# A change to a kernel

A Trainium2 kernel in raw Bass. Each change is traced through the code before it is run; then its result is given, and at the end why.

## The inputs

From the reference program:

~~~python
D_MODEL = 2048
BATCH = 1
SEQ = 256
DEPTH = 1
HEAD_DIM = 64
A_HEADS = 16
A_KV_HEADS = 4
A_WINDOW = 128
A_BLOCK = 128
B_HEADS = 8
B_BLOCK = 256
B_TOPK = 3
B_QCHUNK = 32
C_HEADS = 8
C_LATENT = 128
IDX_HEADS = 8
IDX_DIM = 32
C_TOPK_MAX = 256
C_QCHUNK = 128
REL_BUCKETS = 32
REL_MAX_DIST = 2048
N_ATTN_HEADS = A_HEADS + B_HEADS + C_HEADS
PEER_HEADS = 8
PEER_KEYS = 128
PEER_N = PEER_KEYS * PEER_KEYS
PEER_QDIM = 256
PEER_TOPK = 16
PEER_TCHUNK = 128
EPS = 1e-6
NEG = -1e30
IN_SPLITS = (A_HEADS * HEAD_DIM, A_KV_HEADS * HEAD_DIM, A_KV_HEADS * HEAD_DIM,
             B_HEADS * HEAD_DIM, B_HEADS * HEAD_DIM, B_HEADS * HEAD_DIM,
             C_HEADS * HEAD_DIM, C_LATENT, IDX_HEADS * IDX_DIM, IDX_DIM, IDX_HEADS,
             D_MODEL, D_MODEL, D_MODEL)
IN_COLS = sum(IN_SPLITS)
kernel_name = "hybrid_gated_swa_moba_dsa_peer"
_drawn_inputs = setup_inputs
def setup_inputs(seed: int = 0) -> dict:
    key = jax.random.key(seed)
    ks = jax.random.split(key, 18)
    def nrm(k, shape, scale):
        return jax.random.normal(k, shape, jnp.float32) * scale
    L = DEPTH
    return {
        "x": nrm(ks[0], (BATCH, SEQ, D_MODEL), 1.0),
        "rel_bias": nrm(ks[1], (REL_BUCKETS, N_ATTN_HEADS), 0.5),
        "g_mix": 1.0 + nrm(ks[2], (L, D_MODEL), 0.02),
        "w_in": nrm(ks[3], (L, D_MODEL, IN_COLS), D_MODEL ** -0.5),
        "a_sinks": nrm(ks[4], (L, A_HEADS), 0.5),
        "c_lat_gain": 1.0 + nrm(ks[5], (L, C_LATENT), 0.02),
        "c_w_uk": nrm(ks[6], (L, C_LATENT, C_HEADS, HEAD_DIM), C_LATENT ** -0.5),
        "c_w_uv": nrm(ks[7], (L, C_LATENT, C_HEADS, HEAD_DIM), C_LATENT ** -0.5),
        "w_br_a": nrm(ks[8], (L, A_HEADS * HEAD_DIM, D_MODEL), (A_HEADS * HEAD_DIM) ** -0.5),
        "w_br_b": nrm(ks[9], (L, B_HEADS * HEAD_DIM, D_MODEL), (B_HEADS * HEAD_DIM) ** -0.5),
        "w_br_c": nrm(ks[10], (L, C_HEADS * HEAD_DIM, D_MODEL), (C_HEADS * HEAD_DIM) ** -0.5),
        "w_out": nrm(ks[11], (L, D_MODEL, D_MODEL), D_MODEL ** -0.5),
        "g_ffn": 1.0 + nrm(ks[12], (L, D_MODEL), 0.02),
        "peer_w_q": nrm(ks[13], (L, D_MODEL, PEER_HEADS * PEER_QDIM), D_MODEL ** -0.5),
        "peer_sub_keys": nrm(ks[14], (L, PEER_HEADS, 2, PEER_KEYS, PEER_QDIM // 2), (PEER_QDIM // 2) ** -0.5),
        "peer_u": nrm(ks[15], (L, PEER_N, D_MODEL), D_MODEL ** -0.5),
        "peer_v": nrm(ks[16], (L, PEER_N, D_MODEL), 0.25),
        "g_final": 1.0 + nrm(ks[17], (D_MODEL,), 0.02),
    }
def setup_inputs(seed=0):
    import zlib
    import numpy as np
    out = dict(_drawn_inputs(seed))
    spreads = {}
    factors = {'a_sinks': 23.462, 'c_lat_gain': 5.347, 'g_ffn': 10.319, 'g_final': 7.969}
    for name, (base, spread) in spreads.items():
        noise = np.random.default_rng([zlib.crc32(name.encode()), seed]).standard_normal(out[name].shape)
        drawn = base * np.exp(spread * noise) if base else spread * noise
        out[name] = __import__('jax').numpy.asarray(drawn.astype(out[name].dtype))
    for name, factor in factors.items():
        out[name] = (out[name] * factor).astype(out[name].dtype)
    return out
~~~

## The kernel

This version passes the check below. Parts that the changes do not touch are left out, as marked.

~~~python
import math
from contextlib import ExitStack
import numpy as np
import concourse.bass as bass
from concourse import mybir
F32 = mybir.dt.float32
FR = mybir.dt.float32r
U32 = mybir.dt.uint32
ALU = mybir.AluOpType
ACT = mybir.ActivationFunctionType
AX = mybir.AxisListType
P = 128
T, D = 256, 2048
NT = T // P
NK = D // P
HD = 64
# ... lines 17 to 21 left out
PH, PKEYS, PTOP = 8, 128, 16
EPS = 1e-6
# ... lines 24 to 38 left out
GB = GA + D
GC = GB + D
NRAW, NHL = 4, 2
# ... lines 42 to 45 left out
WIDE = 512
NWIDE = D // WIDE
# ... lines 48 to 55 left out
PICKS = PH * PTOP
GTOK = 4
GROUPS = P // GTOK
NWQ = 4
ACT_GROUP_AT = {(8, 3): 0, (8, 5): 1, (8, 8): 2, (8, 11): 3, (8, 14): 4, (9, 1): 5, (9, 4): 6, (9, 7): 7, (9, 10): 8, (9, 13): 9,
                (10, 1): 10, (10, 4): 11, (10, 7): 12, (10, 10): 13, (10, 13): 14, (11, 1): 15, (11, 3): 16, (11, 6): 17, (11, 9): 18}
DVE_GROUP_AT = {(9, 6): 0, (9, 11): 1, (10, 1): 2, (10, 6): 3, (10, 11): 4, (10, 15): 5, (11, 0): 6, (11, 1): 7, (11, 5): 8,
                (11, 6): 9, (11, 10): 10, (11, 11): 11, (11, 12): 12}
ACT_GROUPS, DVE_GROUPS = len(ACT_GROUP_AT), len(DVE_GROUP_AT)
W_INC = 48
RING = 4
NU = NT * PH
RING_U = 8
N_EARLY = 12
N_LATE = NU - N_EARLY
# ... lines 71 to 79 stand in the diff
def on_pool(u, k):
    return u >= 2 and k in (2, 7, 12) and (u, k) not in ((2, 2), (7, 12), (11, 12))
def quiet(u, k):
    return on_pool(u, k) or on_pool(u, k - 1) or on_pool(u, k - 2)
def dve_dots(u, k):
    return sum(1 for at in EARLY if at <= (u, k) and not on_pool(*at))
def pool_dots(u, k):
    return sum(1 for at in EARLY if at <= (u, k) and on_pool(*at))
EARLY_DOTS = dve_dots(N_EARLY, 0)
def slot_order():
    freed = sorted(range(len(EARLY)), key=lambda n: n + (4.5 if on_pool(*EARLY[n]) else 0))
    slots = list(range(RING_U))
    for n in range(RING_U, len(EARLY)):
        slots.append(slots[freed[n - RING_U]])
    return freed, slots
FREED, SLOT = slot_order()
def pick_plan():
    plan, done = {}, PICK_STEPS
    for u in range(N_EARLY):
        open_at = [k for k in range(PTOP) if (3 <= k < 10 if u == 0 else not quiet(u, k))]
        count = STEPS_BY_UNIT.get(u, 20)
        for n, k in enumerate(open_at):
# ... lines 102 to 107 left out
def bucket_onehots():
# ... lines 109 to 114 left out
    for n, keep in enumerate([(d >= 0) & (d < A_WINDOW), d >= 0]):
        out[np.where(keep, bucket, BUCKETS), n, np.arange(384)] = 1.0
    return out
def build(nc, x, rel_bias, g_mix, w_in, a_sinks, c_lat_gain, c_w_uk, c_w_uv, w_br_a, w_br_b, w_br_c,
# ... lines 119 to 122 left out
    def at(name, kib, shape, dt=F32):
        return nc.alloc_sbuf_tensor_at(name, shape, dt, offset=base + int(kib * K))
    def sem(name):
        return ctx.enter_context(nc.semaphore(name))
    act_hi = at("act_hi", 0, [P, NK, T], FR)
    act_lo = at("act_lo", 16, [P, NK, T], FR)
    w_hi = at("w_hi", 32, [P, NHL, NK, P], FR)
    w_lo = at("w_lo", 48, [P, NHL, NK, P], FR)
# ... lines 131 to 145 left out
    stat = at("stat", 205.0625, [P, 7, 8])
# ... lines 147 to 149 left out
    xin = at("xin", 96, [P, NT, D])
    junk0 = at("junk0", 112, [P, D])
# ... lines 152 to 168 left out
    mg_hi = at("mg_hi", 160, [P, NK * T], FR)
    mg_lo = at("mg_lo", 176, [P, NK * T], FR)
    mtmp = at("mtmp", 192, [P, 2, 3, T])
    msum = at("msum", 198, [P, NRAW, T])
    x1 = at("x1", 96, [P, NT, D])
    subk = at("subk", 112, [P, 2 * PH, P])
    gffn = at("gffn", 120, [P, D])
    junk = at("junk", 144, [P, D])
    wq_raw = at("wq_raw", 0, [P, NWQ, NK, 2 * P])
    ct = at("ct", 0, [P, NT, PKEYS, P])
    u_ring = at("u_ring", 64, [P, RING_U, D])
    h2 = at("h2", 128, [P, NT, D])
    sc = at("sc", 144, [P, NU * 2 * PKEYS])
    h2T = at("h2T", 160, [P, NK, T])
    ones = at("ones", 160, [P, 2, 2, GTOK, PKEYS])
    ones_d = at("ones_d", 144, [P, 2, 2, GTOK, PKEYS])
    qp_st = at("qp_st", 176, [P, 2, T])
    sc_w = at("sc_w", 178, [P, 2, PKEYS])
    sc_r = at("sc_r", 179, [P, 2, PKEYS])
# ... lines 188 to 198 left out
    tp = at("tp", 202.5, [P, PTOP], U32)
    thl = at("thl", 202.5625, [P, 2, PTOP], U32)
    early_dots = at("early_dots", 186, [P, N_EARLY, PTOP])
    late_dots = at("late_dots", 203.125, [P, 2, PTOP])
    dots = [early_dots[:, u] if u < N_EARLY else late_dots[:, u % 2] for u in range(NU)]
    gel = at("gel", 203.25, [P, 2, PTOP])
    coef = at("coef", 203.375, [P, 2, PTOP])
    tsum = at("tsum", 203.625, [P, NU])
    ntop = at("ntop", 203.6875, [P, 1])
    rsum_u = at("rsum_u", 203.75, [P, 1])
    one_col = at("one_col", 203.875, [P, 1])
    one_root = at("one_root", 205.25, [P, 1])
# ... lines 211 to 226 stand in the diff
    h2p = [ps[:, 4 * (1 - t):4 * (1 - t) + 4, :].rearrange("p a b -> p (a b)") for t in range(NT)]
    bias_dram = nc.dram_tensor("bias_by_distance", (32, 384), F32, kind="Internal")
    onehot_dram = nc.inline_tensor(bucket_onehots(), name="bucket_onehots").ap()
    bias_d = bias_dram.ap()
    x1_d = nc.dram_tensor("x1_kept", (P, NT, D), F32, kind="Internal").ap()
    bias_full = nc.dram_tensor("bias_by_query", (32, P, T), F32, kind="Internal").ap()
    x_in = [sem(f"x_in{t}") for t in range(NT)]
    const_in = sem("const_in")
    sink_in = sem("sink_in")
    uk_in = sem("uk_in")
    raw_in = [sem(f"raw_in{i}") for i in range(NRAW)]
    wq_in = [sem(f"wq_in{i}") for i in range(NWQ)]
    ident_ok = sem("ident_ok")
    pads_ok = sem("pads_ok")
    relx_ok = sem("relx_ok")
    hi_done = sem("hi_done")
# ... lines 243 to 249 stand in the diff
    rt_ok = sem("rt_ok")
    xn_ok = sem("xn_ok")
    pre_pe = sem("pre_pe")
    pre_ev = sem("pre_ev")
    bias_out = sem("bias_out")
    bias_sk = sem("bias_sk")
    xt_pe = sem("xt_pe")
    xt_hi = sem("xt_hi")
    xt_lo = sem("xt_lo")
    cn_ok = sem("cn_ok")
    turn_pe = sem("turn_pe")
    turn_ev = sem("turn_ev")
# ... lines 262 to 311 left out
    row_in = [sem(f"row_in{i}") for i in range(RING)]
    row_ok = sem("row_ok")
    ch_ok = sem("ch_ok")
# ... lines 315 to 335 left out
    v_in = [sem(f"v_in{i}") for i in range(RING)]
    vh_ok = sem("vh_ok")
    vl_ok = sem("vl_ok")
    acc_ok = sem("acc_ok")
    fin_pe = sem("fin_pe")
    res_in = [sem(f"res_in{t}") for t in range(NT)]
    sum_ok = sem("sum_ok")
    fin_in = sem("fin_in")
    o_ok = sem("o_ok")
# ... lines 345 to 352 left out
    u_tab, v_tab = peer_u[0], peer_v[0]
    def span(start, size):
        return slice(start, start + size) if isinstance(start, int) else bass.ds(start, size)
    def wait(eng, s, value):
        if not isinstance(value, int) or value > 0:
            eng.wait_ge(s, value)
    def gate_on(eng, s, value, passed):
        if isinstance(value, int):
            return wait(eng, s, value)
        eng.wait_ge(s, value)
        eng.sem_inc(passed, 1)
    def row_slot(n):
# ... lines 365 to 370 stand in the diff
        if n < LATE_OPS:
            eng.wait_ge(dot_ok, EARLY_DOTS + n + 1)
        else:
            eng.wait_ge(row_ok, n - LATE_OPS + 1)
    def attention_bodies(eng, body):
        for kind, (first, bodies, _) in LOOPS.items():
            start = 0
            if first == 0:
                body(kind, 0, 0)
                start = 1
            with eng.Fori(start, bodies) as i:
                body(kind, i, i + first)
    def peeled(eng, count, body):
        body(0)
        with eng.Fori(1, count) as i:
# ... lines 386 to 392 left out
    def _(sp):
# ... lines 394 to 399 left out
        for n, c in enumerate(FIRST_COLS):
            wait(sp, lo_done, n - NRAW + 1)
            sp.dma_start(raw[:, n % NRAW], w_in_v[:, :, c:c + P]).then_inc(raw_in[n % NRAW], W_INC)
        def body(kind, i, b):
            qcol = LOOPS[kind][2]
            cols = [2 * P * i + qcol, 2 * P * i + (qcol + P)]
            cols += [2 * P * b + (g + P * par) for par in range(2) for g in (GA, GB, GC)]
            for j, c in enumerate(cols):
# ... lines 408 to 423 left out
        sp.dma_start(gffn[:, :], g_ffn.to_broadcast([P, D])).then_inc(x1_in, 16)
# ... lines 425 to 439 left out
        def load_v(n):
            sp.dma_start(v_raw[n % RING][:, :], v_blocks[n]).then_inc(v_in[n % RING], 16)
# ... lines 442 to 449 left out
        for n in range(RING, PKEYS):
            sp.wait_ge(acc_ok, n - RING + 1)
            load_v(n)
            if n == 2 * V_FEW + RING - 1:
                for t in range(NT):
                    sp.dma_start(x1f[t][:, :], x1_d[:, t, :]).then_inc(res_in[t], 16)
            if n == 3 * V_FEW + RING - 1:
                sp.dma_start(gfin[:, :], g_final.rearrange("(a d) -> a d", a=1).to_broadcast([P, D])).then_inc(fin_in, 16)
        for t in range(NT):
            for h in range(2):
                cols = slice(D // 2 * h, D // 2 * (h + 1))
                sp.wait_ge(o_ok, 2 * t + h + 1)
                sp.dma_start(out_v[:, t, cols], outst[t][:, cols]).then_inc(out_in, 16)
        sp.wait_ge(out_in, 16 * 2 * NT)
    @block.gpsimd
    def _(pool):
# ... lines 466 to 471 left out
        def mask_bias(g):
# ... lines 473 to 476 left out
            nc.gpsimd.tensor_tensor(cbias[:, :, 0:T], bias_st[:, g % 2], m1, ALU.add).then_inc(cb_ok, 1)
            nc.gpsimd.tensor_tensor(cbias[:, :, T:3 * P], bias_st[:, g % 2, :, P:T], m0, ALU.add).then_inc(cb_ok, 1)
# ... lines 479 to 497 left out
        def merge(i):
            for j in range(NRAW):
                m = NRAW * i + j
                wait(pool, m_lo, m - NRAW + 1)
                pool.wait_ge(m_mul, m + 1)
                nc.gpsimd.tensor_tensor(mtmp[:, j % 2, 0], mtmp[:, j % 2, 0], mtmp[:, j % 2, 1], ALU.add).then_inc(m_sum, 1)
                pool.wait_ge(m_sum, 2 * m + 1)
                nc.gpsimd.tensor_tensor(msum[:, j], mtmp[:, j % 2, 0], mtmp[:, j % 2, 2], ALU.add).then_inc(m_sum, 1)
# ... lines 506 to 510 left out
        def products(n):
            pool.wait_ge(u_in[SLOT[n]], u_count(n))
            for c in range(NWIDE):
                if c % 2 == 0:
                    pool.wait_ge(dot_ok, dve_dots(*EARLY[n + 1 + c // 2]))
                cols = u_ring[:, SLOT[n], WIDE * c:WIDE * c + WIDE]
                last = nc.gpsimd.tensor_tensor(cols, cols, h2[:, n // (PTOP * PH), WIDE * c:WIDE * c + WIDE], ALU.mult)
            last.then_inc(prod_ok, 1)
        for n, (u, k) in enumerate(EARLY):
            if k == 0:
                pool.wait_ge(idx_ok, u + 1)
            if n == RING:
                pool.wait_ge(x1_out, 16)
            if u < 2:
                wait(pool, dot_ok, n - RING + 1)
# ... lines 526 to 536 left out
        for n in range(2 * LATE_OPS):
# ... lines 538 to 542 left out
            elif n in (14, 15):
                pool.wait_ge(acc_ok, V_FEW)
            else:
                op_done(pool, n - 2 if n < 14 else n - RING)
            gather(row_ring[row_slot(n)][:, :], u_tab if n < LATE_OPS else v_tab, unit, k).then_inc(row_in[row_slot(n)], 16)
    @block.scalar
    def _(act):
# ... lines 550 to 552 left out
        def high(n0, j):
            wait(act, blk_done, n0 + (j - NHL + 1))
            act.wait_ge(raw_in[j % NRAW], landed(n0, j))
            nc.scalar.activation(w_hi[:, j % NHL], raw[:, j % NRAW], ACT.Copy).then_inc(hi_done, 1)
        def root(q, cols):
            act.wait_ge(ve_ok, q + 1)
            nc.scalar.activation(stat[:, q, 4:4 + cols], stat[:, q, 2:2 + cols], ACT.Sqrt).then_inc(rt_ok, 1)
        for t in range(NT):
            act.wait_ge(x_in[t], 16)
            wait(act, ssq_ok, t)
            nc.scalar.activation(junk0[:, :], xin[:, t], ACT.Square, accum_out=stat[:, t, 0:1]).then_inc(ssq_ok, 1)
# ... lines 564 to 577 left out
        def turned(n):
# ... lines 579 to 581 left out
            if n == 0:
                nc.scalar.activation(clat[:, :, :], rows, ACT.Copy).then_inc(turn_ev, 1)
                act.wait_ge(turn_ev, 1)
                for t in range(NT):
                    i = nc.scalar.activation(junk0[:, P * t:P * t + P], clat[:, t], ACT.Square, accum_out=stat[:, 2, t:t + 1])
                i.then_inc(ssq_ok, 1)
# ... lines 588 to 591 left out
        for n in range(N_FIRST):
# ... lines 593 to 596 left out
            if n in TURNED:
                r = TURNED.index(n)
                wait(act, turn_pe, r - 1)
# ... lines 600 to 633 left out
            if 5 <= n < 11:
                unit = n - 5
                act.wait_ge(lg_pe, unit + 1)
                wait(act, lg_use, unit - 1)
                nc.scalar.activation(relu_st[:, unit % 2], ps[:, S_BANK + unit % 2, :], ACT.Relu, scale=IDX_SCALE).then_inc(lg_ev, 1)
        turned(N_FIRST - 1)
        def body(kind, i, b):
# ... lines 641 to 645 left out
            def queries(par):
                act.wait_ge(blk_done, n0 + (par + 1))
                wait(act, s_done, 2 * b + (par - 1))
                nc.scalar.activation(q_st[0:64, par, 0], ps[0:64, J + par, 0:T], ACT.Copy).then_inc(q_ready, 1)
                nc.scalar.activation(q_st[64:P, par, 1], ps[64:P, J + par, 0:T], ACT.Copy).then_inc(evac_done, 1)
            def exps(par):
                act.wait_ge(nm_ok, 2 * b + (par + 1))
                for hh in range(2):
                    for t in range(NT):
                        cols = slice(T, 3 * P) if t == 0 else slice(0, T)
                        ins = nc.scalar.activation(probs[:, par, hh, cols], probs[:, par, hh, cols], ACT.Exp,
                                                   bias=smax[:, par, 1, t, hh:hh + 1], accum_out=rsum[:, par, t, hh:hh + 1])
# ... lines 658 to 660 left out
            def probs_t(par):
                act.wait_ge(pt_done, 2 * b + (par + 1))
                wait(act, pv_done, 2 * b + par)
# ... lines 664 to 706 left out
        for c in range(NWIDE):
# ... lines 708 to 712 left out
            for t in range(NT):
                wait(act, sq_ok, 2 * c + t - 1)
                last = nc.scalar.activation(junk[:, span(WIDE * (2 * (c % 2) + t), WIDE)], x1[:, t, WIDE * c:WIDE * (c + 1)], ACT.Square,
                                            accum_out=part[:, t, c:c + 1])
# ... lines 717 to 730 left out
        def exps_of(u):
# ... lines 732 to 734 left out
            nc.scalar.activation(cw_all[:, span(PTOP * u, PTOP)], ts[:, :], ACT.Exp, bias=ntop[:, 0:1],
                                 accum_out=tsum[:, u:u + 1]).then_inc(ex_ok, 1)
        def scores_of(u):
# ... lines 738 to 741 left out
            wait(act, top_ok, u)
            nc.scalar.activation(sc_w[:, :, :], sc[:, span(2 * PKEYS * u, 2 * PKEYS)].rearrange("p (s k) -> p s k", s=2),
                                 ACT.Copy).then_inc(sw_ok, 1)
        def squared(u):
            act.wait_ge(dot_ok, dve_dots(u, PTOP) if u < N_EARLY else EARLY_DOTS + PTOP * (u - N_EARLY + 1))
            wait(act, sum_dot, pool_dots(u, PTOP) if u < N_EARLY else 0)
            nc.scalar.activation(gel[:, 0], dots[u], ACT.Square, scale=2.0 * math.sqrt(0.044715)).then_inc(sqd_ok, 1)
# ... lines 749 to 755 left out
        for w in range(2):
            act.wait_ge(hq_pe, 3 + w)
            nc.scalar.activation(sc[:, PKEYS * w:PKEYS * w + PKEYS], ps[:, S_BANK + w, 0:PKEYS], ACT.Copy).then_inc(hq_ev, 1)
# ... lines 759 to 762 left out
        for w in range(2 * PH):
            t0 = 1 if w < 2 else 0
            act.wait_ge(blk_done, N_WQ + w + 1)
            wait(act, s2_pe, w - 1)
            nc.scalar.activation(qp_st[:, w % 2, P * t0:T], ps[:, J + w % 2, P * t0:T], ACT.Copy).then_inc(qp_ev, 1)
            act.wait_ge(s2_pe, w + 1)
            nc.scalar.activation(sc_by_tile[:, t0:NT, PKEYS * w:PKEYS * w + PKEYS],
                                 ps[:, S_BANK + w % 2, PKEYS * t0:2 * PKEYS].rearrange("p (t k) -> p t k", t=NT - t0),
# ... lines 771 to 790 left out
        def sum_of(u, k):
            act.wait_ge(prod_ok, pool_dots(u, k))
            slot = u_ring[:, SLOT[PTOP * u + k]]
            nc.scalar.activation(slot, slot, ACT.Copy, scale=0.5, accum_out=early_dots[:, u, k:k + 1]).then_inc(sum_dot, 1)
        def picks_turned(tile):
# ... lines 796 to 798 left out
            else:
                for half in range(2):
                    rows = slice(HD * half, HD * half + HD)
# ... lines 802 to 804 left out
        def matrices(G):
            act.wait_ge(c_pe, G + 1)
            nc.scalar.activation(ct[:, 0, :, GTOK * G:GTOK * G + GTOK], ps[:, 6 + G % 2].rearrange("p (t i) -> p i t", t=GTOK),
                                 ACT.Copy).then_inc(c_ev, 1)
        def dve_group_out(j):
            act.wait_ge(dc_pe, j + 1)
            tok = GTOK * (ACT_GROUPS + j)
            nc.scalar.activation(ct[:, 0, :, tok:tok + GTOK], ps[:, 4 + j % 2].rearrange("p (t i) -> p i t", t=GTOK),
                                 ACT.Copy).then_inc(dc_ev, 1)
        def one_hots(G):
            wait(act, c_pe, G - 1)
# ... lines 816 to 844 left out
                if step == 7 and u > 3:
                    exps_of(u)
                    if u + 1 < NU:
                        scores_of(u + 1)
            if k in (6, 11) and on_pool(c, k - 4):
                sum_of(c, k - 4)
            if (c, k) in ACT_GROUP_AT:
                one_hots(ACT_GROUP_AT[c, k])
            if DVE_GROUP_AT.get((c, k), 0):
                dve_group_out(DVE_GROUP_AT[c, k] - 1)
        matrices(ACT_GROUPS - 1)
        dve_group_out(DVE_GROUPS - 1)
# ... lines 857 to 864 stand in the diff
        tanh_of(N_EARLY - 1)
        picks_turned(1)
        def late_matrices(g):
            act.wait_ge(c_pe, ACT_GROUPS + g + 1)
            for half in range(2):
                tok = HD * half + GTOK * g
                last = nc.scalar.activation(ct[:, 1, :, tok:tok + GTOK], ps[:, 4 + 2 * (g % 2) + half].rearrange("p (t i) -> p i t", t=GTOK), ACT.Copy)
            last.then_inc(c_ev, 1)
        for g in range(LATE_GROUPS):
            late_matrices(g)
        act.wait_ge(c_ev, ACT_GROUPS + LATE_GROUPS)
        act.wait_ge(dc_ev, DVE_GROUPS)
# ... lines 877 to 891 stand in the diff
        def mean_root(q, cols, count, summed=False):
            s = stat[:, q]
            if not summed:
                dve.wait_ge(ssq_ok, SSQ[q])
            nc.vector.tensor_scalar(s[:, 2:2 + cols], s[:, 0:cols], 1.0 / count, EPS, ALU.mult, ALU.add).then_inc(ve_ok, 1)
            dve.wait_ge(rt_ok, q + 1)
            nc.vector.reciprocal(s[:, 6:6 + cols], s[:, 4:4 + cols])
            dve.drain()
            nc.vector.tensor_tensor(s[:, 4:4 + cols], s[:, 6:6 + cols], s[:, 6:6 + cols], ALU.mult)
            dve.drain()
            nc.vector.tensor_tensor(s[:, 4:4 + cols], s[:, 4:4 + cols], s[:, 2:2 + cols], ALU.mult)
            dve.drain()
            nc.vector.tensor_scalar(s[:, 4:4 + cols], s[:, 4:4 + cols], -0.5, 1.5, ALU.mult, ALU.add)
            dve.drain()
            nc.vector.tensor_tensor(s[:, 6:6 + cols], s[:, 6:6 + cols], s[:, 4:4 + cols], ALU.mult)
            dve.drain()
        def low(n0, j):
            dve.wait_ge(hi_done, n0 + (j + 1))
            nc.vector.tensor_tensor(w_lo[:, j % NHL], raw[:, j % NRAW], w_hi[:, j % NHL].bitcast(F32), ALU.subtract).then_inc(lo_done, 1)
# ... lines 911 to 913 left out
        for t in range(NT):
            mean_root(t, 1, D)
            nc.vector.tensor_scalar(xin[:, t], xin[:, t], stat[:, t, 6:7], None, ALU.mult).then_inc(xn_ok, 1)
        low(0, 0)
        for k in range(NK):
            dve.wait_ge(xt_hi, k + 1)
            nc.vector.scalar_tensor_tensor(out=act_lo[:, k], in0=ps[:, 2 + k % 4, 0:T], scalar=gains[:, k:k + 1],
                                           in1=act_hi[:, k].bitcast(F32), op0=ALU.mult, op1=ALU.subtract).then_inc(xt_lo, 1)
        low(0, 1)
        def add_logits(unit):
# ... lines 924 to 926 left out
            for m, h in enumerate(heads):
                src = relu_st[:, unit % 2, width * m:width * m + width]
                if h == 0:
                    last = nc.vector.tensor_scalar(part, src, iw[:, t, h:h + 1], None, ALU.mult)
                else:
                    last = nc.vector.scalar_tensor_tensor(out=part, in0=src, scalar=iw[:, t, h:h + 1], in1=part, op0=ALU.mult, op1=ALU.add)
                if m == len(heads) - 1:
                    last.then_inc(lg_use, 1)
                dve.drain()
        def take8(t):
            part = score[:, 0:T] if t else score[:, T:3 * P]
            nc.vector.max(top8[:, :], part)
            dve.drain()
            nc.vector.match_replace(part, top8[:, :], part, TAKEN)
            dve.drain()
        rounds = [(t, r) for r in range(C_TOPK // 8) for t in range(NT)]
        per_block = {11: rounds[0:3], 12: rounds[3:6], 13: rounds[6:9], 14: rounds[9:12], 15: rounds[12:16]}
        for n in range(N_FIRST):
            if n + 2 <= N_FIRST:
                low(0, n + 2)
            if n == 1:
                mean_root(2, 2, LATENT)
                for t in range(NT):
                    nc.vector.tensor_scalar(clat[:, t], clat[:, t], stat[:, 2, 6 + t:7 + t], None, ALU.mult).then_inc(cn_ok, 1)
# ... lines 951 to 960 left out
        nc.vector.tensor_scalar(dsa_mask[:, :], score[:, :], TAKEN / 2, NEG / SCALE, ALU.is_gt, ALU.mult).then_inc(mask_ok, 1)
        def body(kind, i, b):
            n0 = 8 * b + N_FIRST
            def softmax(par):
# ... lines 965 to 970 left out
                for hh in range(2):
                    for t in range(NT):
                        cols = slice(0, T) if t else slice(T, 3 * P)
                        if kind == "c":
                            bias = cbias[:, hh, cols]
                        else:
                            bias = bias_st[:, par, hh] if t else bias_st[:, par, hh, P:T]
                        last = nc.vector.tensor_tensor_reduce(out=probs[:, par, hh, cols], in0=ps[:, S_BANK + hh, cols], in1=bias,
                                                              scale=SCALE, scalar=TAKEN, op0=ALU.add, op1=ALU.max,
                                                              accum_out=smax[:, par, 0, t, hh:hh + 1])
                last.then_inc(s_read, 1)
                dve.drain()
                if kind == "a":
# ... lines 984 to 986 left out
                    dve.drain()
                last = nc.vector.tensor_scalar(smax[:, par, 1], smax[:, par, 0], -1.0, None, ALU.mult)
                if kind == "a":
                    dve.drain()
                    for t in range(NT):
                        last = nc.vector.tensor_tensor(esink[:, par, t], smax[:, par, 1, t], sinks, ALU.add)
                last.then_inc(nm_ok, 1)
            def outputs(par):
                dve.wait_ge(e_done, 2 * b + (par + 1))
                if kind == "a":
                    nc.vector.tensor_tensor(rsum[:, par], rsum[:, par], esink[:, par], ALU.add)
                    dve.drain()
                nc.vector.reciprocal(rsum[:, par], rsum[:, par])
                dve.drain()
                dve.wait_ge(pv_done, 2 * b + (par + 1))
                wait(dve, ot_done, 2 * b + par)
                nc.vector.tensor_tensor(o_st[:, :, :].rearrange("p t (h d) -> p t h d", h=2),
                                        ps[:, O_BANK, 0:2 * P].rearrange("p (t h d) -> p t h d", t=NT, h=2),
                                        rsum[:, par].unsqueeze(3).to_broadcast([P, NT, 2, HD]), ALU.mult).then_inc(o_done, 1)
# ... lines 1006 to 1019 left out
        for c in range(4):
            dve.wait_ge(y_hi, c + 1)
            nc.vector.tensor_tensor(act_lo[:, 4 * c:4 * c + 4], yT[:, 4 * T * c:4 * T * (c + 1)].rearrange("p (k t) -> p k t", t=T),
                                    act_hi[:, 4 * c:4 * c + 4].bitcast(F32), ALU.subtract).then_inc(y_lo, 1)
        low(N_BR, 1)
        def merge(i):
            for j in range(NRAW):
                m = NRAW * i + j
                dve.wait_ge(blk_done, m + (N_BR + 1))
                wait(dve, m_sum, 2 * m - 2)
                nc.vector.scalar_tensor_tensor(out=mtmp[:, j % 2, 0:2].rearrange("p g t -> p (g t)"), in0=gates[:, span(3 * T * m, 2 * T)],
                                               scalar=1.0, in1=ps[:, J + j % 2, :], op0=ALU.add, op1=ALU.mult)
                nc.vector.scalar_tensor_tensor(out=mtmp[:, j % 2, 2], in0=gates[:, span(3 * T * m + 2 * T, T)], scalar=1.0,
                                               in1=ps[:, S_BANK + j % 2, 0:T], op0=ALU.add, op1=ALU.mult).then_inc(m_mul, 1)
                low(NRAW * i + N_BR, j + 2)
                dve.wait_ge(m_hi, m + 1)
                nc.vector.scalar_tensor_tensor(out=mg_lo[:, span(T * m, T)], in0=msum[:, j], scalar=0.5,
                                               in1=mg_hi[:, span(T * m, T)].bitcast(F32), op0=ALU.mult, op1=ALU.subtract).then_inc(m_lo, 1)
        peeled(dve, NK // NRAW, merge)
        for c in range(NWIDE):
# ... lines 1040 to 1045 left out
            cols = x1[:, :, WIDE * c:WIDE * (c + 1)]
            nc.vector.tensor_tensor(cols, cols, ps[:, 2 * (c % 2):2 * (c % 2) + 2, :], ALU.add).then_inc(x1_ok, 1)
# ... lines 1048 to 1050 left out
        for t in range(NT):
            nc.vector.tensor_reduce(stat[:, 3 + t, 0:1], part[:, t, :], AX.X, ALU.add)
        dve.drain()
        for t in range(NT):
            mean_root(3 + t, 1, D, summed=True)
            nc.vector.scalar_tensor_tensor(out=h2[:, t], in0=x1[:, t], scalar=stat[:, 3 + t, 6:7], in1=gffn[:, :],
                                           op0=ALU.mult, op1=ALU.mult).then_inc(h2_ok, 1)
# ... lines 1058 to 1061 left out
        def pick_step(u, step):
# ... lines 1063 to 1065 left out
            dve.drain()
# ... lines 1067 to 1076 left out
            elif step == 3:
                for s in range(2):
                    nc.vector.max_index(ti[:, s, 8:16], tv[:, s, 8:16], sc_r[:, s])
                wait(dve, ex_ok, u)
                nc.vector.tensor_tensor(cand[:, :, :], tv[:, 0].unsqueeze(2).to_broadcast([P, PTOP, PTOP]),
                                        tv[:, 1].unsqueeze(1).to_broadcast([P, PTOP, PTOP]), ALU.add)
# ... lines 1083 to 1097 left out
            elif step == 10:
                nc.vector.tensor_tensor(pick[:, :, :, :], pick[:, :, :, :], ti[:, :, :].unsqueeze(2).to_broadcast([P, 2, PTOP, PTOP]),
                                        ALU.mult)
            elif step == 11:
                nc.vector.tensor_reduce(key_all[:, :, span(PTOP * u, PTOP)], pick[:, :, :, :], AX.X, ALU.add)
            elif step == 12:
                nc.vector.scalar_tensor_tensor(out=idx_all[:, span(PTOP * u, PTOP)], in0=key_all[:, 0, span(PTOP * u, PTOP)],
                                               scalar=float(PKEYS), in1=key_all[:, 1, span(PTOP * u, PTOP)],
                                               op0=ALU.mult, op1=ALU.add).then_inc(idx_ok, 1)
        def dot(u, k):
            slot = SLOT[PTOP * u + k]
            dve.wait_ge(u_in[slot], u_count(PTOP * u + k))
            nc.vector.tensor_tensor_reduce(out=u_ring[:, slot], in0=u_ring[:, slot], in1=h2p[u // PH], scale=0.5, scalar=0.0,
                                           op0=ALU.mult, op1=ALU.add, accum_out=dots[u][:, k:k + 1]).then_inc(dot_ok, 1)
        def gelu_argument(u):
            par = u % 2
            dve.wait_ge(sqd_ok, u + 1)
            nc.vector.scalar_tensor_tensor(out=gel[:, 0], in0=gel[:, 0], scalar=1.0, in1=dots[u],
                                           op0=ALU.add, op1=ALU.mult).then_inc(arg_ok, 1)
        def coefficients(u):
            par = u % 2
            dve.wait_ge(ex_ok, u + 1)
            nc.vector.reciprocal(rsum_u[:, :], tsum[:, u:u + 1])
            dve.wait_ge(th_ok, u + 1)
            nc.vector.scalar_tensor_tensor(out=coef[:, par], in0=gel[:, 1], scalar=1.0, in1=dots[u], op0=ALU.add, op1=ALU.mult)
            dve.drain()
            w = cw_all[:, span(PTOP * u, PTOP)]
            nc.vector.scalar_tensor_tensor(out=w, in0=w, scalar=rsum_u[:, 0:1], in1=coef[:, par],
                                           op0=ALU.mult, op1=ALU.mult).then_inc(cw_ok, 1)
        def one_hots(keys, rows, tok):
            nc.vector.tensor_tensor(rows, iota_f[:, :].unsqueeze(1).to_broadcast([P, GTOK, P]),
                                    pickT[:, 1, tok:tok + GTOK].unsqueeze(2).to_broadcast([P, GTOK, P]), ALU.is_equal)
            for m in range(GTOK):
                last = nc.vector.tensor_scalar(keys[:, m], iota_f[:, :], pickT[:, 0, tok + m:tok + m + 1],
                                               pickT[:, 2, tok + m:tok + m + 1], ALU.is_equal, ALU.mult)
# ... lines 1133 to 1135 left out
        for c, k in EARLY:
# ... lines 1137 to 1146 left out
            if (c, k) in DVE_GROUP_AT:
                j = DVE_GROUP_AT[c, k]
                dve.wait_ge(pk_ev, 1)
                wait(dve, dc_pe, j - 1)
# ... lines 1151 to 1156 left out
            one_hots(ones[:, 0, g % 2], ones[:, 1, g % 2], GTOK * g).then_inc(late_oh, 1)
        def late_op(n):
            slot, unit, k = row_slot(n), N_EARLY + n // PTOP % N_LATE, n % PTOP
            dve.wait_ge(row_in[slot], 16 * row_count(n))
            if n < LATE_OPS:
                nc.vector.tensor_tensor_reduce(out=row_ring[slot][:, :], in0=row_ring[slot][:, :], in1=h2[:, 1], scale=0.5, scalar=0.0,
                                               op0=ALU.mult, op1=ALU.add, accum_out=dots[unit][:, k:k + 1]).then_inc(dot_ok, 1)
                return
            if n == LATE_OPS:
                dve.wait_ge(res_in[1], 16)
            dve.drain()
            nc.vector.scalar_tensor_tensor(out=x1f[1][:, :], in0=row_ring[slot][:, :], scalar=cw_all[:, PTOP * unit + k:PTOP * unit + k + 1],
# ... lines 1169 to 1177 stand in the diff
            for n in OPS_AT[b - 1] if b else ():
                if n < LATE_OPS and n % PTOP == PTOP - 1:
# ... lines 1180 to 1199 stand in the diff
        w_parts, act_parts, mg_parts = (w_hi, w_lo), (act_hi, act_lo), (mg_hi, mg_lo)
        w_wide = [w[:, :, :, :].rearrange("p s (a b) c -> p s a (b c)", b=WIDE // P) for w in w_parts]
        def by_column(out_ap, slot, k0, k1, waits=None):
            for k in range(k0, k1):
                if waits is not None:
                    waits(k)
                for m, (wp, ap) in enumerate(PRODUCTS):
                    last = nc.tensor.matmul(out_ap, w_parts[wp][:, slot, k], act_parts[ap][:, k],
                                            start=(k == k0 and m == 0), stop=(k == k1 - 1 and m == 2))
            return last
        pe.wait_ge(ident_ok, 2)
        pe.wait_ge(const_in, 16 * 4)
# ... lines 1212 to 1216 left out
        for k in range(NK):
            wait(pe, xt_lo, k - 3)
# ... lines 1219 to 1223 left out
        def logits(unit):
            pe.wait_ge(evac_done, 4)
            wait(pe, lg_ev, unit - 1)
            t, heads, width = (0, range(4 * unit, 4 * unit + 4), P) if unit < 2 else (1, range(2 * unit - 4, 2 * unit - 2), T)
            for m, h in enumerate(heads):
# ... lines 1229 to 1231 left out
        def turn(n):
            r = TURNED.index(n)
            pe.wait_ge(evac_done, n + 1)
            wait(pe, turn_ev, r - 1)
# ... lines 1236 to 1240 left out
        for n in range(N_FIRST):
            pe.wait_ge(lo_done, n + 1)
            wait(pe, evac_done, n - 1)
            bank, slot = ps[:, J + n % 2], n % NHL
# ... lines 1245 to 1272 left out
        def body(kind, i, b):
            n0 = 8 * b + N_FIRST
            def weights(j):
                pe.wait_ge(lo_done, n0 + (j + 1))
                pe.wait_ge(evac_done, n0 + (j - 1))
                by_column(ps[:, J + j % 2, 0:T], j % NHL, 0, NK).then_inc(blk_done, 1)
            def scores(par):
                pe.wait_ge(q_ready, 2 * b + (par + 1))
                pe.wait_ge(evac_done, n0 + (par + 1))
                wait(pe, s_read, 2 * b + par)
# ... lines 1283 to 1287 left out
            def turn_probs(par):
                pe.wait_ge(e_done, 2 * b + (par + 1))
                wait(pe, pt_ev, 2 * b + par)
# ... lines 1291 to 1294 left out
            def values(par):
                pe.wait_ge(pt_ev, 2 * b + (par + 1))
                wait(pe, o_done, 2 * b + par)
# ... lines 1298 to 1304 left out
            def turn_outs(par):
                pe.wait_ge(o_done, 2 * b + (par + 1))
                wait(pe, y_ev, 2 * b + par)
# ... lines 1308 to 1328 left out
        def merge(i):
            for j in range(NRAW):
                pe.wait_ge(lo_done, NRAW * i + (N_BR + j + 1))
                wait(pe, m_mul, NRAW * i + (j - 1))
# ... lines 1333 to 1335 left out
                by_column(ps[:, J + j % 2, 0:T], j % NHL, 0, 8, waits)
                by_column(ps[:, J + j % 2, T:2 * T], j % NHL, 8, 12, waits)
                by_column(ps[:, S_BANK + j % 2, 0:T], j % NHL, 12, NK, waits).then_inc(blk_done, 1)
        peeled(pe, NK // NRAW, merge)
        pe.wait_ge(m_mul, NK)
        for c in range(NWIDE):
            wait(pe, x1_ok, c - 1)
            for j in range(NRAW):
# ... lines 1344 to 1346 left out
                for t in range(NT):
                    for kk in range(NRAW):
                        k = NRAW * j + kk
                        for m, (wp, ap) in enumerate(PRODUCTS):
                            last = nc.tensor.matmul(ps[:, 2 * (c % 2) + t, :], mg_parts[ap][:, T * k + P * t:T * k + P * t + P],
                                                    w_wide[wp][:, j % NHL, kk], start=(k == 0 and m == 0), stop=(k == NK - 1 and m == 2))
# ... lines 1353 to 1360 left out
        def turn_h2(t):
            pe.wait_ge(h2_ok, t + 1)
            for kg in range(4):
                wait(pe, ht_ev, 4 * t + kg - 3)
# ... lines 1365 to 1368 left out
        def query_block(w, cols):
            for k in range(NK):
                last = nc.tensor.matmul(ps[:, J + w % 2, cols], wq_raw[:, w // 2 % NWQ, k, P * (w % 2):P * (w % 2) + P], h2T[:, k, cols], start=(k == 0), stop=(k == NK - 1))
# ... lines 1372 to 1377 left out
        for j in range(2):
            pe.wait_ge(wq_in[0], 16)
            query_block(j, slice(0, P)).then_inc(hq_pe, 1)
# ... lines 1381 to 1385 left out
        for j in range(2):
            query_block(j, slice(P, T)).then_inc(blk_done, 1)
# ... lines 1388 to 1391 left out
        for w in range(2, 2 * PH):
            pe.wait_ge(wq_in[w // 2 % NWQ], 16 * (w // 2 // NWQ + 1))
            pe.wait_ge(qp_ev, w - 1)
            query_block(w, slice(0, T)).then_inc(blk_done, 1)
# ... lines 1396 to 1401 left out
        def turn_picks(tile):
            pe.wait_ge(cw_ok, N_EARLY if tile else PH)
            for half in range(tile + 1):
                cols = slice(PICKS * tile - HD * half, PICKS * (tile + 1) - HD * half)
                for m, src in enumerate((key_all[:, 0, cols], key_all[:, 1, cols], cw_all[:, cols])):
                    last = nc.tensor.transpose(ps[:, 5 - 2 * tile - half, P * m:P * m + P], src, ident[:, :])
            last.then_inc(pk_pe, 1)
        def matrices(G):
            pe.wait_ge(oh_ok, G + 1)
            wait(pe, c_ev, G - 1)
            for m in range(GTOK):
                last = nc.tensor.matmul(ps[:, 6 + G % 2, PKEYS * m:PKEYS * m + PKEYS], ones[:, 1, G % 2, m], ones[:, 0, G % 2, m], start=True, stop=True)
            last.then_inc(c_pe, 1)
        def dve_matrices(j):
            pe.wait_ge(od_ok, j + 1)
            wait(pe, dc_ev, j - 1)
            for m in range(GTOK):
                last = nc.tensor.matmul(ps[:, 4 + j % 2, PKEYS * m:PKEYS * m + PKEYS], ones_d[:, 1, j % 2, m], ones_d[:, 0, j % 2, m], start=True, stop=True)
            last.then_inc(dc_pe, 1)
        def late_matrices(g, par):
            pe.wait_ge(late_oh, g + 1)
            pe.wait_ge(c_ev, ACT_GROUPS + g - 1)
            for m in range(GTOK):
                for half in range(2):
                    rows = slice(HD * half, HD * half + HD)
                    last = nc.tensor.matmul(ps[:, 4 + 2 * par + half, PKEYS * m:PKEYS * m + PKEYS], ones[rows, 1, par, m], ones[rows, 0, par, m],
                                            start=True, stop=True)
            last.then_inc(c_pe, 1)
        turn_picks(0)
        pe.wait_ge(pk_ev, 1)
        for at_dot in EARLY[PTOP * PH:]:
            if at_dot in DVE_GROUP_AT:
                dve_matrices(DVE_GROUP_AT[at_dot])
            if at_dot in ACT_GROUP_AT:
                matrices(ACT_GROUP_AT[at_dot])
        turn_picks(1)
        pe.wait_ge(dc_ev, DVE_GROUPS)
        for g in range(LATE_GROUPS):
# ... lines 1440 to 1463 stand in the diff
    import numpy as _np
    import concourse.bacc as _bacc
    from concourse import mybir as _mybir
    from concourse.bass_utils import run_bass_kernel_spmd as _run
    nc = _bacc.Bacc("TRN2", target_bir_lowering=False, num_devices=1)
    arrays, args = {}, []
    for name in _INS:
        a = _np.ascontiguousarray(inputs[name])
        arrays[f"in_{name}"] = a
        args.append(nc.dram_tensor(f"in_{name}", a.shape, _mybir.dt.from_np(a.dtype), kind="ExternalInput").ap())
    args.append(nc.dram_tensor("out_0", (1, T, D), F32, kind="ExternalOutput").ap())
    build(nc, *args)
    r = _run(nc, [arrays], core_ids=[0])
    return r.results[0]["out_0"]
~~~

## The check

Each version is built for the chip and then run in the instruction-level simulator with its race detector on. The run must end, and the outputs must be finite and agree with the reference within bounds. A version can fail by a data race, a semaphore race, a deadlock, NaN or inf, wrong values, a read of memory that it has not written, or a refusal by the build. The simulator fills memory that was never written with NaN and refuses most reads of bytes that still belong to an earlier tile. The race detector takes semaphore waits and drains, with what follows from them, as order. Queue order serves between TensorE's matmuls and transposes, except in the row-tile case below; on another engine it does not order a compute instruction's write after an earlier compute instruction's read, whatever the distance. It also counts as data races, when nothing orders them, two engines on one PSUM bank and 32-partition quadrant, reads included; two matmuls from different row tiles of one tiling mode into one bank and quadrant; and two Pool instructions in which different Q7 cores both read or both write the same 16 partitions, the cores being counted from each operand's start partition. A wait on an engine's compute instruction covers its earlier compute instructions. Most reads of SBUF or PSUM bytes last written under another tensor's name are refused, padding included.

## Change 1, to the kernel above

~~~diff
--- before.py
+++ after.py
@@ -71,9 +71,9 @@
 LATE_GROUPS = PTOP * (N_EARLY - PH) // GTOK
 LATE_OPS = N_LATE * PTOP
 V_FEW = 16
-OPS_AT = {b: [] for b in range(PKEYS + 1)}
+OPS_AT = {b: [] for b in range(PKEYS)}
 for n in range(2 * LATE_OPS):
-    b = n + n // 3 if n < 12 else min(n + 4, PKEYS)
+    b = n + n // 3 if n < 12 else n + 4 - max(n - LATE_OPS, 0) // 10
     OPS_AT[b].append(n)
 EARLY = [(u, k) for u in range(N_EARLY) for k in range(PTOP)]
 STEPS_BY_UNIT = {0: 13, 1: 16, 8: 16, 9: 16, 10: 14, 11: 0}
@@ -211,16 +211,16 @@
     part = at("part", 205.4375, [P, NT, NWIDE])
     pickT = at("pickT", 205.46875, [P, 3, P])
     iota_f = at("iota_f", 206.96875, [P, P])
-    ROW_AT, V_AT, VH_AT = (128, 168, 0, 64), (176, 192, 184, 160), (144, 152)
+    ROW_AT, V_AT, VH_AT = (128, 168, 0, 64), (176, 192, 184, 160), (144, 152, 80, 24)
     row_ring = [at(f"row_ring{i}", kib, [P, D]) for i, kib in enumerate(ROW_AT)]
     v_raw = [at(f"v_raw{i}", kib, [P, D]) for i, kib in enumerate(V_AT)]
     v_lo = [at(f"v_lo{i}", kib, [P, D], FR) for i, kib in enumerate(V_AT)]
     v_hi = [at(f"v_hi{i}", kib, [P, D], FR) for i, kib in enumerate(VH_AT)]
-    c_hi = [at(f"c_hi{i}", kib, [P, NT, P], FR) for i, kib in enumerate((205.46875, 202.0625))]
-    c_lo = [at(f"c_lo{i}", kib, [P, NT, P], FR) for i, kib in enumerate((206.46875, 204))]
+    c_hi = [at(f"c_hi{i}", kib, [P, NT, P], FR) for i, kib in enumerate((205.46875, 202.0625, 88, 89))]
+    c_lo = [at(f"c_lo{i}", kib, [P, NT, P], FR) for i, kib in enumerate((206.46875, 204, 90, 91))]
     x1f = [at(f"x1f{t}", kib, [P, D]) for t, kib in enumerate((72, 8))]
     gfin = at("gfin", 16, [P, D])
-    outst = [at(f"outst{t}", kib, [P, D]) for t, kib in enumerate((80, 24))]
+    outst = [at(f"outst{t}", kib, [P, D]) for t, kib in enumerate((128, 168))]
     ps = ctx.enter_context(nc.psum_tensor("ps", [P, 8, 512], F32))
     J, S_BANK, O_BANK, T_BANK, PT_BANK = 0, 2, 4, 5, 6
     SK_BANK = 4
@@ -243,7 +243,7 @@
     lo_done = sem("lo_done")
     blk_done = sem("blk_done")
     evac_done = sem("evac_done")
-    SSQ = {0: 1, 1: 2, 2: 3, 5: 4, 6: 5}
+    SSQ = {0: 1, 1: 2, 2: 3, 5: 5, 6: 7}
     sq_ok = sem("sq_ok")
     ssq_ok = sem("ssq_ok")
     ve_ok = sem("ve_ok")
@@ -365,6 +365,8 @@
         return n % 2 if n < 12 else n % RING
     def u_count(n):
         return 16 * sum(1 for m in range(n + 1) if SLOT[m] == SLOT[n])
+    def hi_slot(b):
+        return b % NHL if b < PKEYS // 2 else b % RING
     def row_count(n):
         return sum(1 for m in range(n + 1) if row_slot(m) == row_slot(n))
     def op_done(eng, n):
@@ -857,8 +859,8 @@
         act.wait_ge(dc_pe, DVE_GROUPS)
         def high_v(b):
             act.wait_ge(v_in[b % RING], 16 * (b // RING + 1))
-            wait(act, acc_ok, b - 1)
-            nc.scalar.activation(v_hi[b % NHL][:, :], v_raw[b % RING][:, :], ACT.Copy).then_inc(vh_ok, 1)
+            wait(act, acc_ok, b - 1 if b < PKEYS // 2 + NHL else max(b - RING + 1, PKEYS // 2))
+            nc.scalar.activation(v_hi[hi_slot(b)][:, :], v_raw[b % RING][:, :], ACT.Copy).then_inc(vh_ok, 1)
         for b in range(NHL):
             high_v(b)
         squared(N_EARLY - 1)
@@ -877,15 +879,17 @@
         for b in range(PKEYS):
             if b >= NHL:
                 high_v(b)
-            nc.scalar.activation(c_hi[b % NHL][:, :, :], ct[:, :, b], ACT.Copy).then_inc(ch_ok, 1)
+            nc.scalar.activation(c_hi[hi_slot(b)][:, :, :], ct[:, :, b], ACT.Copy).then_inc(ch_ok, 1)
             for n in OPS_AT[b - 1] if b else ():
                 if n < LATE_OPS and n % PTOP == PTOP - 1:
                     squared(N_EARLY + n // PTOP)
                     tanh_of(N_EARLY + n // PTOP)
         nc.scalar.activation(one_root[:, :], one_col[:, :], ACT.Sqrt)
         for t in range(NT):
-            act.wait_ge(sum_ok, t + 1)
-            nc.scalar.activation(outst[t][:, :], x1f[t][:, :], ACT.Square, accum_out=stat[:, 5 + t, 0:1]).then_inc(ssq_ok, 1)
+            for h in range(2):
+                cols = slice(D // 2 * h, D // 2 * (h + 1))
+                act.wait_ge(sum_ok, 2 * t + h + 1)
+                nc.scalar.activation(outst[t][:, cols], x1f[t][:, cols], ACT.Square, accum_out=stat[:, 5 + t, h:h + 1]).then_inc(ssq_ok, 1)
             root(5 + t, 1)
     @block.vector
     def _(dve):
@@ -1169,9 +1173,9 @@
                                            in1=x1f[1][:, :], op0=ALU.mult, op1=ALU.add).then_inc(row_ok, 1)
         for b in range(PKEYS):
             dve.wait_ge(vh_ok, b + 1)
-            nc.vector.tensor_tensor(v_lo[b % RING][:, :], v_raw[b % RING][:, :], v_hi[b % NHL][:, :].bitcast(F32), ALU.subtract)
+            nc.vector.tensor_tensor(v_lo[b % RING][:, :], v_raw[b % RING][:, :], v_hi[hi_slot(b)][:, :].bitcast(F32), ALU.subtract)
             dve.wait_ge(ch_ok, b + 1)
-            nc.vector.tensor_tensor(c_lo[b % NHL][:, :, :], ct[:, :, b], c_hi[b % NHL][:, :, :].bitcast(F32), ALU.subtract).then_inc(vl_ok, 1)
+            nc.vector.tensor_tensor(c_lo[hi_slot(b)][:, :, :], ct[:, :, b], c_hi[hi_slot(b)][:, :, :].bitcast(F32), ALU.subtract).then_inc(vl_ok, 1)
             for n in OPS_AT[b - 2] if b > 1 else ():
                 if n < LATE_OPS and n % PTOP == PTOP - 1:
                     coefficients(N_EARLY + n // PTOP)
@@ -1180,20 +1184,47 @@
                     gelu_argument(N_EARLY + n // PTOP)
             for n in OPS_AT[b]:
                 late_op(n)
-        for n in OPS_AT[PKEYS]:
-            late_op(n)
         dve.wait_ge(res_in[0], 16)
         dve.wait_ge(fin_in, 16)
         dve.drain()
-        for t in range(NT):
-            dve.wait_ge(fin_pe, t + 1)
-            nc.vector.tensor_tensor(x1f[t][:, :], x1f[t][:, :], ps[:, 4 * t:4 * t + 4, :].rearrange("p a b -> p (a b)"), ALU.add).then_inc(sum_ok, 1)
-        for t in range(NT):
-            mean_root(5 + t, 1, D)
-            for h in range(2):
-                cols = slice(D // 2 * h, D // 2 * (h + 1))
-                nc.vector.scalar_tensor_tensor(out=outst[t][:, cols], in0=x1f[t][:, cols], scalar=stat[:, 5 + t, 6:7], in1=gfin[:, cols],
-                                               op0=ALU.mult, op1=ALU.mult).then_inc(o_ok, 1)
+        def add_half(t, h):
+            cols = slice(D // 2 * h, D // 2 * (h + 1))
+            dve.wait_ge(fin_pe, 2 * t + h + 1)
+            nc.vector.tensor_tensor(x1f[t][:, cols], x1f[t][:, cols], ps[:, 4 * t + 2 * h:4 * t + 2 * h + 2, :].rearrange("p a b -> p (a b)"),
+                                    ALU.add).then_inc(sum_ok, 1)
+        def mean_square(t):
+            s = stat[:, 5 + t]
+            dve.wait_ge(ssq_ok, SSQ[5 + t])
+            nc.vector.tensor_scalar(s[:, 3:4], s[:, 0:1], s[:, 1:2], 1.0 / D, ALU.add, ALU.mult)
+            dve.drain()
+            nc.vector.tensor_scalar(s[:, 2:3], s[:, 3:4], EPS, None, ALU.add).then_inc(ve_ok, 1)
+        def inverse_root(t):
+            s = stat[:, 5 + t]
+            dve.wait_ge(rt_ok, 6 + t)
+            nc.vector.reciprocal(s[:, 6:7], s[:, 4:5])
+            dve.drain()
+            nc.vector.scalar_tensor_tensor(out=s[:, 4:5], in0=s[:, 6:7], scalar=s[:, 6:7], in1=s[:, 2:3], op0=ALU.mult, op1=ALU.mult)
+            dve.drain()
+            nc.vector.tensor_scalar(s[:, 4:5], s[:, 4:5], -0.5, 1.5, ALU.mult, ALU.add)
+            dve.drain()
+            nc.vector.tensor_tensor(s[:, 6:7], s[:, 6:7], s[:, 4:5], ALU.mult)
+            dve.drain()
+        def out_half(t, h):
+            cols = slice(D // 2 * h, D // 2 * (h + 1))
+            nc.vector.scalar_tensor_tensor(out=outst[t][:, cols], in0=x1f[t][:, cols], scalar=stat[:, 5 + t, 6:7], in1=gfin[:, cols],
+                                           op0=ALU.mult, op1=ALU.mult).then_inc(o_ok, 1)
+        add_half(0, 0)
+        add_half(0, 1)
+        add_half(1, 0)
+        mean_square(0)
+        add_half(1, 1)
+        inverse_root(0)
+        out_half(0, 0)
+        mean_square(1)
+        out_half(0, 1)
+        inverse_root(1)
+        out_half(1, 0)
+        out_half(1, 1)
     @block.tensor
     def _(pe):
         PRODUCTS = ((0, 0), (0, 1), (1, 0))
@@ -1440,24 +1471,25 @@
             late_matrices(g, g % 2)
         pe.wait_ge(c_ev, ACT_GROUPS + LATE_GROUPS)
         v_parts, c_parts = (v_hi, v_lo), (c_hi, c_lo)
-        v_slots = (NHL, RING)
-        def add_block(i, first=False, final=False):
+        def add_block(i, v_slots, first=False, final=False):
             for j in range(RING):
                 pe.wait_ge(vl_ok, RING * i + (j + 1))
                 for t in range(NT):
                     for c in range(4):
                         for m, (vp, cp) in enumerate(PRODUCTS):
-                            last = nc.tensor.matmul(ps[:, 4 * t + c, :], c_parts[cp][j % NHL][:, t],
+                            last = nc.tensor.matmul(ps[:, 4 * t + c, :], c_parts[cp][j % v_slots[0]][:, t],
                                                     v_parts[vp][j % v_slots[vp]][:, WIDE * c:WIDE * c + WIDE],
                                                     start=(first and j == 0 and m == 0), stop=(final and j == RING - 1 and m == 2))
-                    if final and j == RING - 1:
-                        last.then_inc(fin_pe, 1)
+                        if final and j == RING - 1 and c % 2:
+                            last.then_inc(fin_pe, 1)
                 if not (final and j == RING - 1):
                     last.then_inc(acc_ok, 1)
-        add_block(0, first=True)
-        with pe.Fori(1, PKEYS // RING - 1) as i:
-            add_block(i)
-        add_block(PKEYS // RING - 1, final=True)
+        add_block(0, (NHL, RING), first=True)
+        with pe.Fori(1, PKEYS // RING // 2) as i:
+            add_block(i, (NHL, RING))
+        with pe.Fori(PKEYS // RING // 2, PKEYS // RING - 1) as i:
+            add_block(i, (RING, RING))
+        add_block(PKEYS // RING - 1, (RING, RING), final=True)
 _INS = ["x", "rel_bias", "g_mix", "w_in", "a_sinks", "c_lat_gain", "c_w_uk", "c_w_uv", "w_br_a", "w_br_b", "w_br_c",
         "w_out", "g_ffn", "peer_w_q", "peer_sub_keys", "peer_u", "peer_v", "g_final"]
 def kernel(**inputs):
~~~

### Trace

1. Hunks in the diff's order.
- `OPS_AT`: keys 0..127, with late ops from 74 on moved up.
- Buffers: `v_hi` gains slots at 80 and 24 KiB, `c_hi` at 88 and 89, `c_lo` at 90 and 91; `outst` moves to 128 and 168.
- `SSQ`: entries 5 and 6 become 5 and 7.
- `hi_slot` is added, and `high_v` gets a new `acc_ok` wait.
- ACT: `c_hi` slot choice changes, and the final Square runs in halves.
- DVE: slot choice changes, the `OPS_AT[PKEYS]` tail is removed, and the final norm is rewritten in halves.
- PE: `add_block` takes `v_slots`, `fin_pe` rises twice per tile, and there are two `Fori` ranges.

2. `OPS_AT`. `LATE_OPS` = 4*16 = 64, so n runs 0..127. n=11 gives 14, n=12 gives 16, n=64 gives 68, n=73 gives 77, n=74 gives 78-1=77, and n=127 gives 131-6=125. Every key is below 128, so there is no KeyError and no op is lost without the removed tail. The sequence never decreases, so ops stay in n order, as `row_slot` and `row_ok` assume. Every n below 64 keeps its block, so the `squared` and `coefficients` placement is unchanged.

3. Can the earlier ops meet missing coefficients or rows? n=63 sits at b=67 and `coefficients(15)` runs at b=69. Unit 15 is first used by n=112, at 116-4=112. n=64 still sits at b=68 behind `res_in[1]`, which SP issues after `acc_ok` 32. Pool gathers n after op n-4, and DVE waits for `row_in`. Two ops at b=77 are separated by `dve.drain()` in `late_op`. No cycle arises.

4. Bytes of the new slots. `ct[:, t, b]` starts at 64t + 0.5b KiB. `v_hi[2]` at 80..88 covers t=1, b=32..47. `v_hi[3]` at 24..32 covers t=0, b=48..63. `c_hi` and `c_lo` at 88..92 cover t=1, b=48..55. Neighbours are `x1f[1]` 72..80, `gfin` 16..24, `x1f[0]` 8..16, and `row_ring` 0..8 and 64..72; all abut without overlap. From b=66 the live `ct` columns start at 33 and 97 KiB, clear of every new slot.

5. Is the first write late enough? `hi_slot(66)` = 2, and the wait is max(63, 64) = 64. `acc_ok` 64 means PE finished block 63, which had waited for `vl_ok` 64. That increment sits on DVE's read of `ct[:, :, 63]`, which followed `ch_ok` 64. All `ct` readers up to b=63 are therefore complete, and b=67 waits for 64 as well. DVE's `c_lo[2]` at b=66 follows `vh_ok` 67, so it inherits the order. Closed.

6. Reuse of slots by hand:
- b=64, slot 0: wait 63; last user is block 62, done at 63.
- b=65, slot 1: wait 64; last user is block 63.
- b=68, slot 0: wait 65; last user is block 64.
- b=100, slot 0: wait 97; last user is block 96.
- b=127, slot 3: wait 124; last user is block 123.

`c_hi` is written after `high_v(b)` on the same queue, behind that same wait. DVE's reads of the old slot precede the `vl_ok` PE waited on. The old two-slot waits for b<64 are unchanged.

7. Do PE's slots match? 128//4//2 = 16. Block 0..3 and i=1..15 (blocks 4..63) use `j % 2` for hi and c, `j % 4` for `v_lo`. i=16..30 and the final i=31 use `j % 4` throughout. Block 62 has j=2, slot 0, and block 66 has j=2, slot 2; both agree with `hi_slot`. `c_lo` also uses `v_slots[0]`, as DVE writes it. `v_lo` stays at `b % RING`. `start` stays on the first group only, and `stop` covers each bank in the last block.

8. `fin_pe`. In the last block `if final and j == RING - 1 and c % 2` is inside the c loop, giving increments at (t,c) = (0,1), (0,3), (1,1), (1,3), four in all. `add_half(t, h)` waits for 2t+h+1 and reads banks 4t+2h and 4t+2h+1. The Trainium skill's TensorE page states that MATMULs complete in program order, so both banks are final. PE is then writing other banks, so is there a bank collision? At `fin_pe` 1 the read covers banks 0 and 1 while PE is in 2 and above. Closed. `acc_ok` ends at 127, and the largest wait is 124.

9. `outst` at 128..136 and 168..176 has the bytes of `row_ring[0]` and `row_ring[1]`. Last uses are n=124 and n=125. DVE waits for their `row_in` and reads them before `add_half(0, 0)`. ACT's Square waits for `sum_ok` on a later DVE instruction, which covers those reads. `h2[:, 1]` at 136..144 and `v_raw` at 160 and 176 do not overlap. PE may still be reading `v_hi[3]` at 24, which explains the move; nothing now writes it. SP reads `outst` only after `o_ok`.

10. ACT tail and counts. `ssq_ok` stands at 3 before it; halves give 4, 5, then 6, 7, matching `SSQ`. `ve_ok` stands at 5 after q=0..4; `mean_square(0)` makes 6, which `root(5, 1)` awaits. `rt_ok` 6 and 7 match `6 + t`. `sum_ok` order (0,0), (0,1), (1,0), (1,1) matches 2t+h+1. Deadlock? ACT holds at `root(5)` until `mean_square(0)`, which needs only `ssq_ok` 5. DVE then issues `add_half(1, 1)` before it waits for `rt_ok` 6. ACT finishes both t=1 squares, and `mean_square(1)` gets 7. No cycle.

11. `stat` begins at 209984 bytes, and row 6 at +192 = 210176, which is exactly `one_root` (205.25 KiB). `one_root` is written by ACT before the squares. Is the later accumulator write to `stat[:, 6, 0:1]` ordered after it? `ssq_ok` 5, then `ve_ok` 6, then ACT's wait in `root(5)` orders it. All reads of row 6 follow writes named `stat`: columns 0 and 1 by ACT, 3 and 2 by DVE, 4 by ACT, 6 by DVE.

12. `mean_square` operands: `tensor_scalar` with a [P,1] scalar and the immediate 1/D. The Trainium skill's page on DVE scalar operands gives an immediate as fp32 whatever the dtype of the other scalar, so the mix is legal. It yields (s0+s1)/D, then a drain, then + EPS: the same value as before.

13. `inverse_root`: s6 = 1/s4, drain, s4 = s6*s6*s2, drain, 1.5-0.5*s4, drain, s6*s4, drain. This is the former Newton step with two multiplies fused. s2 is ordered through `ve_ok` and `rt_ok`. Each reuse of s4 and s6 has a drain before it. `out_half` overwrites ACT's square junk after `rt_ok`, which covers both squares. The DVE drain after `res_in[0]` and `fin_in` orders the last late op before `add_half(1, 0)`.

14. Remaining exposure is in omitted address lines. The riskiest new access is `v_hi[2]` and `v_hi[3]` over `ct`, closed by `max(b - RING + 1, PKEYS // 2)`. No fault was found; the forecast is a pass.

Verdict before the run: it passes the check (chance of passing: 91 in 100).

### Result

The version passed the check. It also gave the right result on a Trainium2 chip.

## Why change 1 passed

A near version failed with a data race:

~~~text
RaceCondition: Single-core race (core 0)
WRITE(c_hi0_150) without proper synchronization with prior op READ(c_hi0_150) which is DVE instruction #1630, but this WRITE is only synchronized with DVE instructions through #1626.
Prior Instruction I-7122 : DVE TensorTensor wait:S[ch_ok]>=65 out=[dt.float32r@c_lo0_152_set:[[256, 128], [1, 256]]] in=[dt.float32@ct_99_set+8192:[[32768, 128], [16384, 2], [1, 128]], dt.float32@c_hi0_150_set:[[256, 128], [1, 256]]] op=AluOpType.subtract  update:S[vl_ok]++1
[cut]
~~~

From that version to this one:

~~~diff
--- before.py
+++ after.py
@@ -217,6 +217,6 @@
     v_lo = [at(f"v_lo{i}", kib, [P, D], FR) for i, kib in enumerate(V_AT)]
     v_hi = [at(f"v_hi{i}", kib, [P, D], FR) for i, kib in enumerate(VH_AT)]
-    c_hi = [at(f"c_hi{i}", kib, [P, NT, P], FR) for i, kib in enumerate((205.46875, 202.0625))]
-    c_lo = [at(f"c_lo{i}", kib, [P, NT, P], FR) for i, kib in enumerate((206.46875, 204))]
+    c_hi = [at(f"c_hi{i}", kib, [P, NT, P], FR) for i, kib in enumerate((205.46875, 202.0625, 88, 89))]
+    c_lo = [at(f"c_lo{i}", kib, [P, NT, P], FR) for i, kib in enumerate((206.46875, 204, 90, 91))]
     x1f = [at(f"x1f{t}", kib, [P, D]) for t, kib in enumerate((72, 8))]
     gfin = at("gfin", 16, [P, D])
@@ -880,5 +880,5 @@
             if b >= NHL:
                 high_v(b)
-            nc.scalar.activation(c_hi[b % NHL][:, :, :], ct[:, :, b], ACT.Copy).then_inc(ch_ok, 1)
+            nc.scalar.activation(c_hi[hi_slot(b)][:, :, :], ct[:, :, b], ACT.Copy).then_inc(ch_ok, 1)
             for n in OPS_AT[b - 1] if b else ():
                 if n < LATE_OPS and n % PTOP == PTOP - 1:
@@ -1176,5 +1176,5 @@
             nc.vector.tensor_tensor(v_lo[b % RING][:, :], v_raw[b % RING][:, :], v_hi[hi_slot(b)][:, :].bitcast(F32), ALU.subtract)
             dve.wait_ge(ch_ok, b + 1)
-            nc.vector.tensor_tensor(c_lo[b % NHL][:, :, :], ct[:, :, b], c_hi[b % NHL][:, :, :].bitcast(F32), ALU.subtract).then_inc(vl_ok, 1)
+            nc.vector.tensor_tensor(c_lo[hi_slot(b)][:, :, :], ct[:, :, b], c_hi[hi_slot(b)][:, :, :].bitcast(F32), ALU.subtract).then_inc(vl_ok, 1)
             for n in OPS_AT[b - 2] if b > 1 else ():
                 if n < LATE_OPS and n % PTOP == PTOP - 1:
@@ -1478,5 +1478,5 @@
                     for c in range(4):
                         for m, (vp, cp) in enumerate(PRODUCTS):
-                            last = nc.tensor.matmul(ps[:, 4 * t + c, :], c_parts[cp][j % NHL][:, t],
+                            last = nc.tensor.matmul(ps[:, 4 * t + c, :], c_parts[cp][j % v_slots[0]][:, t],
                                                     v_parts[vp][j % v_slots[vp]][:, WIDE * c:WIDE * c + WIDE],
                                                     start=(first and j == 0 and m == 0), stop=(final and j == RING - 1 and m == 2))
~~~

The easiest place to break is just after the slots switch at block 64: from block 66 on, the `acc_ok` wait of `high_v` loosens from `b - 1` to `max(b - RING + 1, PKEYS // 2)`. ACT's `c_hi` copy has no wait of its own on its readers; it stands behind that one.

At b=66 the wait is 64. `acc_ok` 64 follows `vl_ok` 64, so it covers DVE only through block 63. The near version still wrote `c_hi[b % NHL]`, slot 0, which DVE reads for block 64. The message names that pair: a WRITE of `c_hi0_150` against the DVE read waiting for `ch_ok` 65, instruction #1630, with order only through #1626. The write is likely block 66's, since the message does not name its block. PE's reads of block 64 in `c_hi[0]` and `c_lo[0]` were equally uncovered by the code; the message printed does not show them.

Here `hi_slot(66)` is 2, at 88 KiB, over `ct` columns that block 63's readers have finished. Slot 0 returns at b=68 behind `acc_ok` 65, which follows `vl_ok` 65 and PE's matmuls of block 64. DVE and PE use the same four slots. The deciding rule is the checker's, confirmed by the message: only waits and drains order a write after another engine's read. The kernel before the change kept two slots but waited for `b - 1`, 65 at b=66.

The trace in hindsight. The forecast was right. Step 6 decided it, with its line that `c_hi` is written "behind that same wait"; steps 5 and 7 supply the first use and PE's matching slots.

Step 4 is false in "`x1f[1]` 72..80" and "`x1f[0]` 8..16": the code gives `(72, 8)`, so `x1f[0]` is at 72 and `x1f[1]` at 8. The set of bytes is the same, so the finding that nothing overlaps stands.

Step 14 left tiles at omitted addresses open; the pass shows that no such conflict was reported in the simulator run. The chip run gave the right result as well.

To carry over. When a ring is deepened and its wait loosened, list every buffer whose reuse rests on that same wait, and check that each has the new depth in its writer and in all its readers, at the first block with the looser wait.
